# A change to a kernel

A Trainium2 kernel in raw Bass. Each change is traced through the code before it is run; then its result is given, and at the end why.

## The inputs

From the reference program:

~~~python
D_MODEL = 1024
BATCH = 1
SEQ = 256
DEPTH = 2
HEAD_DIM = 64
ROPE_THETA = 10000.0
NORM_EPS = 1e-6
Q_BLOCK = 128
NEG_INF = -1e30
NSA_Q_HEADS = 8
NSA_KV_HEADS = 2
NSA_GROUP = NSA_Q_HEADS // NSA_KV_HEADS
N_BRANCH = 3
CMP_LEN = 32
CMP_STRIDE = 16
CMP_HIDDEN = 256
SLC_LEN = 64
SLC_TOPN = 16
WIN_LEN = 512
FORCE_BONUS = 1e4
DIL_PAIRS = ((128, 1), (512, 4), (2048, 16))
DIL_N_GROUPS = len(DIL_PAIRS)
DIL_HEADS_PER_GROUP = 4
DIL_SLOT_HEADS = DIL_N_GROUPS * DIL_HEADS_PER_GROUP
DIL_MAX_WINDOW = max(w for w, _ in DIL_PAIRS)
SB_HEADS = D_MODEL // HEAD_DIM
D_FF = 2816
CONV_WIDTH = 3
NSA_Q_COLS = NSA_Q_HEADS * HEAD_DIM
NSA_KV_COLS = 2 * N_BRANCH * NSA_KV_HEADS * HEAD_DIM
NSA_GATE_COLS = NSA_Q_HEADS * N_BRANCH
DIL_COLS = 3 * DIL_SLOT_HEADS * HEAD_DIM
EVEN_IN = NSA_Q_COLS + NSA_KV_COLS + NSA_GATE_COLS + DIL_COLS
EVEN_OUT = NSA_Q_HEADS * HEAD_DIM + DIL_HEADS_PER_GROUP * HEAD_DIM
ODD_IN = 3 * SB_HEADS * HEAD_DIM
ODD_OUT = SB_HEADS * HEAD_DIM
def setup_inputs(seed: int = 0) -> dict:
    key = jax.random.key(seed)
    ks = jax.random.split(key, 13)
    n_even = (DEPTH + 1) // 2
    n_odd = DEPTH // 2
    f32 = jnp.float32
    def w(k, shape, fan_in):
        return jax.random.normal(k, shape, f32) * fan_in ** -0.5
    return {
        'x': jax.random.normal(ks[0], (BATCH, SEQ, D_MODEL), f32),
        'norm_g': 1.0 + 0.05 * jax.random.normal(ks[1], (DEPTH, 4, D_MODEL), f32),
        'even_w_in': w(ks[2], (n_even, D_MODEL, EVEN_IN), D_MODEL),
        'even_w_out': w(ks[3], (n_even, EVEN_OUT, D_MODEL), EVEN_OUT),
        'cmp_pe': 0.02 * jax.random.normal(ks[4], (n_even, 2, CMP_LEN, HEAD_DIM), f32),
        'cmp_w1': w(ks[5], (n_even, 2, CMP_LEN * HEAD_DIM, CMP_HIDDEN), CMP_LEN * HEAD_DIM),
        'cmp_w2': w(ks[6], (n_even, 2, CMP_HIDDEN, HEAD_DIM), CMP_HIDDEN),
        'odd_w_in': w(ks[7], (n_odd, D_MODEL, ODD_IN), D_MODEL),
        'odd_w_out': w(ks[8], (n_odd, ODD_OUT, D_MODEL), ODD_OUT),
        'ffn_w_up': w(ks[9], (DEPTH, D_MODEL, 2 * D_FF), D_MODEL),
        'ffn_conv_w': w(ks[10], (DEPTH, CONV_WIDTH, 2 * D_FF), CONV_WIDTH),
        'ffn_conv_b': 0.02 * jax.random.normal(ks[11], (DEPTH, 2 * D_FF), f32),
        'ffn_w_down': w(ks[12], (DEPTH, D_FF, D_MODEL), D_FF),
    }
def setup_inputs(seed=0):
    import zlib
    import numpy as np
    out = dict(_drawn_inputs(seed))
    spreads = {}
    factors = {}
    for name, (base, spread) in spreads.items():
        noise = np.random.default_rng([zlib.crc32(name.encode()), seed]).standard_normal(out[name].shape)
        drawn = base * np.exp(spread * noise) if base else spread * noise
        out[name] = jnp.asarray(drawn.astype(out[name].dtype))
    for name, factor in factors.items():
        out[name] = (out[name] * factor).astype(out[name].dtype)
    return out
~~~

## The kernel

This version passes the check below. Parts that the changes do not touch are left out, as marked.

~~~python
from contextlib import ExitStack
import numpy as np
import concourse.bass as bass
from concourse import mybir
F32 = mybir.dt.float32
F32R = mybir.dt.float32r
BF16 = mybir.dt.bfloat16
U32 = mybir.dt.uint32
ALU = mybir.AluOpType
ACT = mybir.ActivationFunctionType
AX = mybir.AxisListType
P = 128
SEQ = 256
TT = SEQ // P
D = 1024
KT = D // P
HD = 64
EPS = 1e-6
NEG = -1e30
NSA_HEADS = 8
NSA_G = 2
NSA_PER = NSA_HEADS // NSA_G
BRANCH = 3
CMP_LEN = 32
CMP_STRIDE = 16
NC = (SEQ - CMP_LEN) // CMP_STRIDE + 1
# ... lines 27 to 29 left out
CMP_H = 256
CKT = CMP_LEN * HD // P
DIL = (1, 4, 16)
DIL_WINDOW = (128, 512, 2048)
NG = len(DIL)
SLOTS = 4
# ... lines 36 to 39 left out
SCALE = HD ** -0.5
BLK = 512
UNIT = 4 * BLK
RING = 4
LOOK = 2
UP_CHUNKS = 2 * FT * P // BLK
EVEN_KT = (NSA_HEADS + SLOTS) * HD // P
STAGES = [("in0", 7 * 2 + 4), ("out0", 2 * EVEN_KT // 4), ("up0", UP_CHUNKS * 2), ("down0", 2 * FT // 4),
          ("in1", 6 * 2), ("out1", 2 * KT // 4), ("up1", UP_CHUNKS * 2), ("down1", 2 * FT // 4)]
FIRST_UNIT = {}
NUNITS = 0
for _name, _n in STAGES:
    FIRST_UNIT[_name] = NUNITS
    NUNITS += _n
# ... lines 54 to 60 stand in the diff
        def sem(name):
            return ctx.enter_context(nc.semaphore(name))
        def sb(name, shape, dt=F32, c=ctx):
            return c.enter_context(nc.sbuf_tensor(name, shape, dt))
        h = sb("h", [P, TT, D])
        xn = sb("xn", [P, TT, D])
        xpair = sb("xpair", [P, KT, 2, SEQ], F32R)
        xhi, xlo = xpair[:, :, 0, :], xpair[:, :, 1, :]
        raw = sb("raw", [P, RING, UNIT])
        whi = sb("whi", [P, RING, UNIT], F32R)
        wlo = sb("wlo", [P, RING, UNIT], F32R)
        c_gpre = sb("c_gpre", [P, D])
        c_gpost = sb("c_gpost", [P, D])
        c_conv = sb("c_conv", [P, 2 * UP_CHUNKS * 4 * 4])
        c_rope = sb("c_rope", [P, 2, 2, TT, HD])
        c_ropec = sb("c_ropec", [2 * NC, 2, HD])
        c_cmask = sb("c_cmask", [P, 2, TT, NC])
        c_mask = sb("c_mask", [P, NG + 1, SEQ], BF16)
        c_identf = sb("c_identf", [P, P])
        c_identb = sb("c_identb", [P, P], BF16)
        c_tri = sb("c_tri", [P, 2, P])
        wg_parts = sb("wg_parts", [P, KT, 2 * CPAD], F32R)
        tri_r = wg_parts[:].rearrange("p k n -> p (k n)")[:, 0:2 * P].rearrange("p (a c) -> p a c", a=2)
        c_w2 = sb("c_w2", [P, 2, 2, HD])
        c_pe2 = sb("c_pe2", [P, 2, CKT])
# ... lines 86 to 91 stand in the diff
        qkT = sb("qkT", [P, 18, SEQ], F32, a)
        gates = sb("gates", [P, TT, NSA_HEADS * BRANCH], F32, a)
# ... lines 94 to 129 left out
        act_g = sb("act_g", [P, 2, 2, SEQ], F32, a)
        hidf = sb("hidf", [P, 2, 2, SEQ], F32, a)
# ... lines 132 to 146 stand in the diff
        post_sq, post_ms, post_rstd, post_yg, post_h = (
            sem(s) for s in ("post_sq", "post_ms", "post_rstd", "post_yg", "post_h"))
        in_free_act = sem("in_free_act")
        rope_parts, staged, turned, turned_out = sem("rope_parts"), sem("staged"), sem("turned"), sem("turned_out")
        wg_pad, wg_done, gate_ready, gate_out, gate_turned, gate_tanh, gate_done = (
            sem(s) for s in ("wg_pad", "wg_done", "gate_ready", "gate_out", "gate_turned", "gate_tanh", "gate_done"))
        x2_turned, x2_out, xb_pad, xb_sum, xb_hid, xb_split = (
            sem(s) for s in ("x2_turned", "x2_out", "xb_pad", "xb_sum", "xb_hid", "xb_split"))
        hid_out, hid_turned, hid_gelu, hid_spread = (
            sem(s) for s in ("hid_out", "hid_turned", "hid_gelu", "hid_spread"))
        cmp_ready, kc_prod, kc_rot, vc_out, kc_turned, kc_out = (
            sem(s) for s in ("cmp_ready", "kc_prod", "kc_rot", "vc_out", "kc_turned", "kc_out"))
# ... lines 159 to 179 left out
        ITEMS = [("dil", 2 * pair + e, t) for pair in range(SLOTS // 2) for t in reversed(range(TT)) for e in range(2)] + \
# ... lines 181 to 204 left out
        EVEN_END, ODD_END = ends(EVEN_STEPS, FIRST_UNIT["in0"]), ends(ODD_STEPS, FIRST_UNIT["in1"])
# ... lines 206 to 208 left out
        T_BANK = (4, 4, 4, 0)
        UP_BANK = (2, 6)
        def y_bank(p, t, c):
# ... lines 212 to 218 stand in the diff
            return slice(c * BLK, (c + 1) * BLK)
        def maps_of(n):
            return NG if ITEMS[n][0] == "dil" else 4
        def exps_until(n):
            return sum(1 if kind == "dil" else 4 for kind, _, _ in ITEMS[:n + 1])
        def coefs_until(n):
            return sum(1 if kind == "dil" else 2 for kind, _, _ in ITEMS[:n + 1])
        block = ctx.enter_context(nc.Block())
# ... lines 227 to 236 stand in the diff
                                     (tables_in, c_pe2[:], pe2), (late_in, c_w2[:], cmpw2),
                                     (late_in, c_ropec[:], ropec), (late_in, c_cmask[:], cmask),
                                     (late_in, c_rows[:], rows), (late_in, c_tri[:], tri), (late_in, c_conv[:], convw)):
                sp.dma_start(dst, src).then_inc(signal, 16)
            rounds = (NUNITS - RING) // RING
            with sp.Fori(0, rounds) as i:
                for s in range(RING):
                    sp.wait_ge(lo_done, RING * i + (s + 1))
                    sp.dma_start(raw[:, s, :], weights[bass.ds(RING * i + (RING + s), 1)]
                                 .rearrange("u p n -> (u p) n")).then_inc(raw_in[s], 16)
            for u in range(RING + rounds * RING, NUNITS):
                sp.wait_ge(lo_done, u - RING + 1)
                sp.dma_start(raw[:, u % RING, :], weights[u]).then_inc(raw_in[u % RING], 16)
            for t in range(TT):
                for c in range(2):
                    sp.wait_ge(post_h, 2 * (3 * TT + t) + c + 1)
                    sp.dma_start(out[t * P:(t + 1) * P, colhalf(c)], h[:, t, colhalf(c)]).then_inc(out_done, 16)
            sp.wait_ge(out_done, 16 * 2 * TT)
        @block.scalar
        def _(act):
# ... lines 257 to 264 stand in the diff
                if wait_used:
                    act.wait_ge(unit_used, at[0] - (RING - 1))
# ... lines 267 to 275 stand in the diff
            def split_ahead(u):
# ... lines 277 to 288 stand in the diff
                squares(p, 0)
                post_squares(p - 1, 1)
                pre_his(p, 0)
                squares(p, 1)
                pre_his(p, 1)
                if p < 3:
# ... lines 295 to 301 stand in the diff
                    act.wait_ge(pre_tr, 2 * (p * TT + t) + c + 1)
                    act.copy(xhi[:, 4 * c:4 * c + 4, t * P:(t + 1) * P],
                             ps[:, T_BANK[p] + 2 * t + c, :].rearrange("p (k c) -> p k c", c=P)).then_inc(pre_hi, 1)
            def post_squares(p, part):
                order = Y_ORDER[p]
                cut = 2 if p == 0 else 3
                for c, t in order[:cut] if part == 0 else order[cut:]:
                    act.wait_ge(y_done[t], 2 * p + c + 1)
                    act.activation(xn[:, t, colhalf(c)], ps[:, y_bank(p, t, c), :], ACT.Square,
                                   scale=D ** -0.5, accum_out=meanh[:, 1, t, c:c + 1]).then_inc(post_sq, 1)
# ... lines 312 to 327 stand in the diff
                act.wait_ge(it_max, n + 1)
                if n >= 3:
                    act.wait_ge(it_turned, n - 2)
                if kind == "dil":
                    act.activation(probs[:, s, 0:NG * w].rearrange("p (m c) -> p m c", c=w),
                                   psh[:, o:o + NG, 0:w], ACT.Exp, bias=stat[:, v, 0:1],
                                   accum_out=stat[:, v, 4:5]).then_inc(it_exp, 1)
                else:
                    for m in range(4):
                        act.activation(probs[:, s, m * w:(m + 1) * w], psh[:, o + m, 0:w], ACT.Exp,
                                       bias=stat[:, v, m:m + 1], accum_out=stat[:, v, 4 + m:5 + m]).then_inc(it_exp, 1)
# ... lines 339 to 344 left out
            def tile_hi(tile):
                act.wait_ge(it_pv, TILE_DONE[tile])
                act.copy(xhi[:, tile, :], ps[:, 6 + tile % 2, 0:SEQ]).then_inc(ot_hi, 1)
            u = FIRST_UNIT["in0"]
            for step in EVEN_STEPS:
# ... lines 350 to 356 left out
                if step == ("unit", 0, 0):
                    act.wait_ge(wg_in, 16)
                    act.wait_ge(wg_pad, 1)
# ... lines 360 to 377 stand in the diff
                        v = psh[par * HD:(par + 1) * HD, 12:16, :].rearrange("p k (m two) -> p k m two", two=2)
                        act.copy(x2[par * HD:(par + 1) * HD, :, :], v[:, :, :, par]).then_inc(x2_out, 1)
                elif step == ("unit", 1, 1):
                    act.wait_ge(xb_sum, 4)
                    act.wait_ge(xb_pad, 1)
                    act.copy(xb_parts[:, :, :, 0:2 * NC], xbf[:].rearrange("p a (k n) -> p a k n", k=CKT)).then_inc(xb_hid, 1)
                elif step[0] == "turn":
# ... lines 385 to 387 left out
                    act.copy(qkT[:, 4 * (c - 1):4 * (c - 1) + n, :], psh[:, 8:8 + n, :]).then_inc(turned_out, 1)
                elif step == ("cmp1", 1, 1):
                    act.wait_ge(unit_used, EVEN_END["cmp1", 1])
                    act.copy(hid[:], ps[0:2 * CPAD, 6:8, 0:CMP_H]).then_inc(hid_out, 1)
                elif step == ("hidT",):
                    act.wait_ge(hid_turned, 1)
                    act.activation(hidT[:], ps[:, 6, 0:4 * 2 * NC].rearrange("p (k n) -> p k n", k=4),
                                   ACT.Gelu_apprx_tanh).then_inc(hid_gelu, 1)
# ... lines 396 to 402 stand in the diff
                    it_probs(0)
                    it_probs(1)
# ... lines 405 to 411 stand in the diff
                    tile_hi(TILE_OUT[n])
                if n + 2 < NI:
# ... lines 414 to 421 left out
            def ffn(layer):
                pre(2 * layer + 1)
                act.wait_ge(late_in, 16 * LATE)
                act.preload_act_table_set("gelu_apprx_tanh_and_others")
                u0, k0 = FIRST_UNIT[f"up{layer}"], layer * UP_CHUNKS
                def identities(par, at, cofs):
                    b0 = up_bank(layer, par)
# ... lines 429 to 434 left out
                    for bank in range(2):
                        if not first:
                            act.wait_ge(up_sum, 2 * (at - 1) + (2 * layer * (UP_CHUNKS - 1) + bank + 1))
                        for m in (2 * bank, 2 * bank + 1):
                            act.activation(conv[:, par, m, :], ps[:, b0 + m, 0:SEQ], ACT.Identity,
                                           scale=c_conv[:, bass.ds(cofs + (4 * m + 2), 1)],
# ... lines 441 to 522 left out
        def _(dve):
            def split(slot, at):
                dve.wait_ge(hi_done, at + 1)
                dve.tensor_tensor(wlo[:, slot, :], raw[:, slot, :], whi[:, slot, :].bitcast(F32),
# ... lines 527 to 533 stand in the diff
                    dve.wait_ge(hi_done, u + 1)
                    dve.wait_ge(first_lo, before + 1)
                dve.tensor_tensor(wlo[:, slot, uhalf(i)], raw[:, slot, uhalf(i)], whi[:, slot, uhalf(i)].bitcast(F32),
                                  ALU.subtract).then_inc(lo_done if i else first_lo, 1)
            def split_ahead(u):
                v = u + LOOK
                if v < NUNITS:
                    split(v % RING, v)
            def pre_ms_of(p, t):
                dve.wait_ge(pre_sq, 2 * (p * TT + t + 1))
# ... lines 544 to 550 stand in the diff
                                             c_gpre[:, colhalf(c)], ALU.mult, ALU.mult).then_inc(pre_xn, 1)
# ... lines 552 to 558 stand in the diff
            def post_gain(p, c, t):
                dve.wait_ge(post_sq, 4 * p + Y_ORDER[p].index((c, t)) + 1)
                dve.tensor_tensor(xn[:, t, colhalf(c)], ps[:, y_bank(p, t, c), :], c_gpost[:, colhalf(c)],
                                  ALU.mult).then_inc(post_yg, 1)
            def post_ms_of(p, t):
                dve.wait_ge(post_sq, 4 * p + Y_ORDER[p].index((1, t)) + 1)
                dve.tensor_scalar(ms[:, 1, t:t + 1], meanh[:, 1, t, 0:1], meanh[:, 1, t, 1:2], EPS, ALU.add,
# ... lines 566 to 572 left out
            def junction(p):
# ... lines 574 to 588 left out
                if p < 3:
                    pre_los(p + 1, 0)
# ... lines 591 to 606 stand in the diff
                if c >= 2:
                    dve.wait_ge(staged, TT * (c - 1))
                parts = {1: [(0, 8, 0)], 2: [(0, 8, 0)], 3: [(0, 4, 0), (4, 8, 1)], 4: [(0, 8, 1)], 5: [(0, 4, 1)]}[c]
                for t in range(TT):
                    src = ps[:, bank + t, :].rearrange("p (h d) -> p h d", d=HD)
# ... lines 612 to 625 left out
            for step in EVEN_STEPS:
# ... lines 627 to 632 left out
                if step == ("unit", 0, 0):
                    dve.wait_ge(wg_done, 1)
                    dve.tensor_tensor(wg_parts[:, :, CPAD:CPAD + NSA_HEADS * BRANCH], c_wg[:],
                                      wg_parts[:, :, 0:NSA_HEADS * BRANCH].bitcast(F32), ALU.subtract).then_inc(wg_done, 1)
                elif step[0] == "unit" and step[2] == 1 and 2 <= step[1] <= 5:
                    rotate(step[1])
# ... lines 639 to 644 stand in the diff
                    dve.tensor_tensor(xb_parts[:, :, :, CPAD:CPAD + 2 * NC], xbf[:].rearrange("p a (k n) -> p a k n", k=CKT),
                                      xb_parts[:, :, :, 0:2 * NC].bitcast(F32), ALU.subtract).then_inc(xb_split, 1)
                elif step == ("gateT",):
                    dve.wait_ge(gate_tanh, 1)
                    dve.tensor_scalar(gates[:], gates[:], 0.5, 0.5, ALU.mult, ALU.add).then_inc(gate_done, 1)
                elif step == ("x2T",):
# ... lines 651 to 660 left out
                elif step == ("hidT",):
                    dve.wait_ge(hid_gelu, 1)
                    dve.wait_ge(vc_zero, 1)
                    for k in range(2):
                        src = hidT[:, 2 + k, :].rearrange("p (g n) -> p g n", g=2)
# ... lines 666 to 669 left out
                elif step == ("cmp2",):
# ... lines 671 to 673 left out
                    src = ps[0:2 * NC, 7, 0:HD]
# ... lines 675 to 847 left out
            def sb_softplus(n, hd):
                sp = sb_sp[:, n % 3, hd]
# ... lines 850 to 859 left out
            for step in ODD_STEPS:
                if step[0] == "unit":
# ... lines 862 to 870 left out
                    if step[1] in ODD_TILE and step[2] == 1:
                        c = step[1]
                        dve.wait_ge(unit_used, ODD_END["unit", c])
                        b0 = 4 * (c % 2)
                        dve.tensor_scalar(qkT[:, ODD_TILE[c]:ODD_TILE[c] + 4, :], psh[:, b0:b0 + 4, :],
                                          SCALE if c % 2 else 1.0, None, ALU.mult).then_inc(turned_out, 1)
# ... lines 877 to 886 left out
            plain_stage("out1")
            junction(2)
# ... lines 889 to 896 stand in the diff
                ins = pool.memset(wg_parts[:, :, o + NSA_HEADS * BRANCH:o + CPAD].bitcast(F32), 0.0)
            ins.then_inc(wg_pad, 1)
            def power(p, which, t, ready, done):
                pool.wait_ge(ready, TT * p + t + 1)
# ... lines 901 to 908 stand in the diff
                ins = pool.memset(xb_parts[:, :, :, o:o + 2].bitcast(F32), 0.0)
            ins.then_inc(xb_pad, 1)
# ... lines 911 to 947 left out
            def sb_split(n, hd):
# ... lines 949 to 953 left out
                pool.tensor_tensor(sb_splo[:, n % 2, hd], sb_sp[:, n % 3, hd], sb_sphi[:, n % 2, hd].bitcast(F32),
                                   ALU.subtract).then_inc(sb_spl, 1)
# ... lines 956 to 959 left out
            ffn(1)
        @block.tensor
# ... lines 962 to 968 stand in the diff
            def three(out, s_hi, s_lo, m_hi, m_lo, start, stop, shared=False):
                pe.matmul(out, s_hi, m_hi, start=start, stop=False, skip_group_check=shared)
                pe.matmul(out, s_hi, m_lo, start=False, stop=False, skip_group_check=shared)
                return pe.matmul(out, s_lo, m_hi, start=False, stop=stop, skip_group_check=shared)
            def tile_block(slot, b, kt, ohi, olo, t, out, start, stop):
                cols, tok = slice(b * BLK, (b + 1) * BLK), slice(t * P, (t + 1) * P)
                return three(out, ohi[:, kt, tok], olo[:, kt, tok], whi[:, slot, cols], wlo[:, slot, cols], start, stop)
# ... lines 976 to 986 left out
            def channel_blocks(slot, par, half):
                for m in range(4):
                    for b in range(4):
                        kt = 4 * half + b
                        cols = slice(b * BLK + m * P, b * BLK + (m + 1) * P)
                        ins = three(psh[:, 4 * par + m, :], whi[:, slot, cols], wlo[:, slot, cols],
                                    xhi[:, kt, :], xlo[:, kt, :], kt == 0 and m % 2 == 0, kt == KT - 1, True)
                ins.then_inc(unit_used, 1)
            def channel_unit(u, par, half):
                pe.wait_ge(lo_done, u + 1)
                channel_blocks(u % RING, par, half)
            def first_units(u0, p, bank=0, tile_ready=None):
                def products(x, w, u, blocks, t):
                    for b in blocks:
                        kt = 4 * (u - u0) + b
                        ins = pe.matmul(ps[:, bank + t, :], x[:, kt, t * P:(t + 1) * P],
                                        w[:, u % RING, b * BLK:(b + 1) * BLK], start=kt == 0 and x is xhi and w is whi,
# ... lines 1004 to 1029 stand in the diff
                    ins = low(u0 + 1, t)
                    if t == TT - 1:
# ... lines 1032 to 1037 stand in the diff
                    c, kt, u, b = blk // kts, blk % kts, u0 + blk // 4, blk % 4
                    if b == 0 or blk == first:
                        pe.wait_ge(lo_done, u + 1)
                    if ready is not None and c == 0:
                        ready(kt, tiles)
                    for t in tiles:
                        ins = tile_block(u % RING, b, kt, ohi, olo, t, ps[:, y_bank(p, t, c), :], kt == 0, kt == kts - 1)
                        if kt == kts - 1:
                            ins.then_inc(y_done[t], 1)
                    if b == 3 and tiles[-1] == TT - 1:
                        if kt == kts - 1:
                            pe.wait_ge(y_done[TT - 1], 2 * p + c + 1)
                            pe.sem_inc(unit_used, 1)
                        else:
                            ins.then_inc(unit_used, 1)
            def out_proj(name, p, kts, ohi, olo, first, ready=None):
                tail = 2 * kts - 8
# ... lines 1055 to 1062 stand in the diff
                if n >= 2:
                    pe.wait_ge(it_exp, exps_until(n - 1))
                for g in range(NG):
                    for e in range(2):
                        hd = g * SLOTS + ITEMS[n + e][1]
                        rows = slice(HD * e, HD * e + HD)
# ... lines 1069 to 1077 left out
            def nsa_qk(n):
                _, j, t = ITEMS[n]
                o, w = s_half(n), P * (t + 1)
                tok = slice(t * P, (t + 1) * P)
# ... lines 1082 to 1084 left out
                for g in range(NSA_G):
                    rows = slice(g * HD, (g + 1) * HD)
# ... lines 1087 to 1126 left out
            def dil_values(n):
                t = ITEMS[n][2]
                o = tile_out(n, n + 1)
                for m in range(NG):
                    for kt in range(t + 1):
                        k = m * (t + 1) + kt
                        for e in range(2):
                            v0 = V_DIL + (m * SLOTS + ITEMS[n + e][1]) * HD
# ... lines 1135 to 1138 left out
            def nsa_values(n):
                _, j, t = ITEMS[n]
# ... lines 1141 to 1143 left out
                for br in range(2):
                    for kt in range(t + 1):
                        for g in range(NSA_G):
                            k, v0 = (2 * g + br) * (t + 1) + kt, (V_SLC, V_WIN)[br] + g * HD
# ... lines 1148 to 1152 left out
            for step in EVEN_STEPS:
# ... lines 1154 to 1156 left out
                if step[0] == "unit":
                    c, half = step[1:]
                    if c >= 2 and half == 0:
                        if c == 2:
                            pe.wait_ge(in_free_act, 1)
# ... lines 1162 to 1167 left out
                            pe.wait_ge(cs_step, 1)
                            in_unit(u, 6, half)
# ... lines 1170 to 1176 stand in the diff
                    for kt in range(KT):
                        for part in (xhi, xlo):
                            ins = pe.matmul(ps[0:2 * CPAD, 7, 0:SEQ], wg_parts[:, kt, :], part[:, kt, :],
                                            start=kt == 0 and part is xhi, stop=kt == KT - 1 and part is xlo)
                    ins.then_inc(gate_ready, 1)
                elif step == ("gateT",):
                    pe.wait_ge(gate_out, 1)
                    pe.wait_ge(late_in, 16 * LATE)
# ... lines 1185 to 1189 left out
                elif step == ("x2T",):
                    pe.wait_ge(in_free_act, 1)
                    pe.wait_ge(gate_out, 1)
                    for kg in range(4):
                        for t in range(TT):
                            src = xn[:, 0, t * BLK + kg * P:t * BLK + (kg + 1) * P]
# ... lines 1196 to 1209 left out
                elif step[0] == "cmp1":
# ... lines 1211 to 1215 left out
                    for b in range(8):
                        kt = 8 * half + b
                        cols = slice(b * CMP_H, (b + 1) * CMP_H)
# ... lines 1219 to 1410 left out
def lay_out(x, norm_g, even_w_in, even_w_out, cmp_pe, cmp_w1, cmp_w2, odd_w_in, odd_w_out, ffn_w_up, ffn_conv_w,
# ... lines 1412 to 1432 left out
    c1 = cmp_w1[0].reshape(2, 2, 8, P, CMP_H).transpose(0, 1, 3, 2, 4).reshape(4, P, UNIT)
# ... lines 1434 to 1439 left out
    weights = np.concatenate([in0[:5], c1[:1], in0[5:6], c1[1:2], in0[6:7], c1[2:3], in0[7:8], c1[3:], in0[8:], blocks_out(w_out0), up(0),
# ... lines 1441 to 1443 left out
    wgate = w[:, gate0:dil0].reshape(KT, P, NSA_HEADS * BRANCH).transpose(1, 0, 2)
    cmpw2 = cmp_w2[0].reshape(2, 2, P, HD).transpose(2, 0, 1, 3)
    pe2 = cmp_pe[0].reshape(2, CKT, 2, HD).transpose(2, 3, 0, 1).reshape(P, 2, CKT)
    gpre = norm_g[:, 0::2].reshape(4, D)
    gpost = norm_g[:, 1::2].reshape(4, D)
    taps = np.concatenate([ffn_conv_w, ffn_conv_b[:, None]], axis=1)
    convw = taps.reshape(2, 4, 2, UP_CHUNKS, 2, P).transpose(5, 0, 3, 2, 4, 1).reshape(P, -1)
# ... lines 1451 to 1456 left out
    rope = np.stack([tab * f32(SCALE), tab], axis=1)
    ends = np.arange(NC) * CMP_STRIDE + CMP_LEN - 1
    ropec = np.tile(rotary(ends), (1, 2, 1)).transpose(1, 0, 2)
    seen = ends[None, :] <= np.arange(SEQ)[:, None]
    cmask = np.stack([np.where(seen, 0.0, NEG), seen]).reshape(2, TT, P, NC).transpose(2, 0, 1, 3)
    t, k = P + np.arange(P)[:, None], np.arange(SEQ)[None, :]
    ok = [(k <= t) & (t - k <= win) & ((t - k) % dil == 0) for win, dil in zip(DIL_WINDOW, DIL)]
    ok.append(np.arange(P)[:, None] < np.arange(SEQ)[None, :])
    masks = np.where(np.stack(ok, 1), 0.0, NEG)
    tri = -np.stack([np.arange(P)[:, None] >= np.arange(P)[None, :], np.ones((P, P))], 1)
    row = np.arange(P)[:, None]
    pairsum = (row % CPAD == np.arange(2 * NC)[None, :]) & (row < 2 * CPAD)
# ... lines 1469 to 1476 stand in the diff
    from concourse.bass_utils import run_bass_kernel_spmd
    arrays = lay_out(**{n: np.asarray(v) for n, v in inputs.items()})
    nc = bacc.Bacc("TRN2", target_bir_lowering=False, num_devices=1)
    args = {n: nc.dram_tensor(f"in_{n}", v.shape, mybir.dt.from_np(v.dtype), kind="ExternalInput").ap()
            for n, v in arrays.items()}
    out = nc.dram_tensor("out_0", (SEQ, D), F32, kind="ExternalOutput").ap()
    build(nc, out=out, **args)
    r = run_bass_kernel_spmd(nc, [{f"in_{n}": v for n, v in arrays.items()}], core_ids=[0])
    return r.results[0]["out_0"].reshape(1, SEQ, D)
~~~

## The check

Each version is built for the chip and then run in the instruction-level simulator with its race detector on. The run must end, and the outputs must be finite and agree with the reference within bounds. A version can fail by a data race, a semaphore race, a deadlock, NaN or inf, wrong values, a read of memory that it has not written, or a refusal by the build. The simulator fills memory that was never written with NaN and refuses most reads of bytes that still belong to an earlier tile. The race detector takes semaphore waits and drains, with what follows from them, as order. Queue order serves between TensorE's matmuls and transposes, except in the row-tile case below; on another engine it does not order a compute instruction's write after an earlier compute instruction's read, whatever the distance. It also counts as data races, when nothing orders them, two engines on one PSUM bank and 32-partition quadrant, reads included; two matmuls from different row tiles of one tiling mode into one bank and quadrant; and two Pool instructions in which different Q7 cores both read or both write the same 16 partitions, the cores being counted from each operand's start partition. A wait on an engine's compute instruction covers its earlier compute instructions. Most reads of SBUF or PSUM bytes last written under another tensor's name are refused, padding included.

## Change 1, to the kernel above

~~~diff
--- before.py
+++ after.py
@@ -54,7 +54,7 @@
 TQ, TDQ, TDK, TSLC, TWIN = 0, 4, 10, 16, 17
 V_KC, V_VC, V_SLC, V_WIN, V_DIL = 0, 128, 256, 384, 512
 TABLES, LATE = 3, 6
-def build(nc, x, weights, wgate, cmpw2, pe2, gpre, gpost, convw, rope, ropec, cmask, rows, masks, identf, tri,
+def build(nc, x, weights, wgate, cmpw2, pe2, gpre, gpost, convw, rope, ropec, cmask, rows, masks, gcol, tri,
           out):
     ctx = ExitStack()
     with ctx:
@@ -86,6 +86,8 @@
         meanh = sb("meanh", [P, 2, TT, 2])
         ms = sb("ms", [P, 2, TT])
         rstd = sb("rstd", [P, 2, TT])
+        rstdh = sb("rstdh", [P, TT])
+        c_gcol = sb("c_gcol", [P, KT])
         mhalf = sb("mhalf", [P, 1])
         a = ctx.enter_context(ExitStack())
         vbuf = sb("vbuf", [P, TT, 1280], F32, a)
@@ -132,15 +134,29 @@
         ps = ctx.enter_context(nc.psum_tensor("ps", [P, 8, BLK], F32))
         psq = ps[:, :, :].rearrange("p b (q c) -> p (b q) c", c=P)
         psh = ps[:, :, :].rearrange("p b (q c) -> p (b q) c", c=SEQ)
-        ident_in, gpre_in, gpost_in, wg_in, tables_in, late_in = (
-            sem(s + "_in") for s in ("ident", "gpre", "gpost", "wg", "tables", "late"))
+        HALVED = 2
+        PIECES = [(0, 0, 1), (0, 1, 2), (0, 2, 4), (1, 0, 2), (1, 2, 4)]
+        SPLIT_ONCE = sum(1 for _, _, b1 in PIECES if b1 < 4)
+        def piece_of(i):
+            u, b0, b1 = PIECES[i]
+            return u, slice(b0 * BLK, b1 * BLK), b1 == 4
+        def pieces_until(i):
+            return sum(1 for _, _, b1 in PIECES[:i + 1] if b1 < 4)
+        def normed_until(p, t):
+            return 2 * ((p - 1) * TT + t)
+        ROW_K, ROW_T0, ROW_T1 = 4, 5, 6
+        gcol_in, gpre_in, gpost_in, wg_in, tables_in, late_in = (
+            sem(s + "_in") for s in ("gcol", "gpre", "gpost", "wg", "tables", "late"))
         x_in = [sem(f"x_in{t}") for t in range(TT)]
         out_done = sem("out_done")
         raw_in = [sem(f"raw_in{s}") for s in range(RING)]
-        first_in = [sem(f"first_in{i}") for i in range(4)]
+        first_in = [sem(f"first_in{i}") for i in range(len(PIECES))]
         first_hi, first_lo = sem("first_hi"), sem("first_lo")
         hi_done, lo_done, unit_used = sem("hi_done"), sem("lo_done"), sem("unit_used")
         half_set, mask_cast = sem("half_set"), sem("mask_cast")
+        warm_set, ident_zero, ident_set = sem("warm_set"), sem("ident_zero"), sem("ident_set")
+        row_gain, row_hi, row_lo, half_rstd, rope_set = (
+            sem(s) for s in ("row_gain", "row_hi", "row_lo", "half_rstd", "rope_set"))
         pre_sq, pre_ms, pre_rstd, pre_xn, pre_tr, pre_hi, pre_lo = (
             sem("pre_" + s) for s in ("sq", "ms", "rstd", "xn", "tr", "hi", "lo"))
         y_done = [sem(f"y_done{t}") for t in range(TT)]
@@ -212,7 +228,6 @@
             return 2 * (1 - t) + c if p == 0 else (0, 2, 4)[p - 1] + 2 * t + c
         def up_bank(layer, par):
             return 4 * ((par + 1 - layer) % 2)
-        HALVED = 2
         def uhalf(i):
             return slice(i * UNIT // 2, (i + 1) * UNIT // 2)
         def colhalf(c):
@@ -227,10 +242,11 @@
         @block.sync
         def _(sp):
             sp.dma_start(h[:, 0, :], x[0:P, :]).then_inc(x_in[0], 16)
-            for u in range(HALVED):
-                for i in range(2):
-                    sp.dma_start(raw[:, u, uhalf(i)], weights[u, :, uhalf(i)]).then_inc(first_in[2 * u + i], 16)
-            sp.dma_start(h[:, 1, :], x[P:2 * P, :]).then_inc(x_in[1], 16)
+            for i in range(len(PIECES)):
+                u, cols, done = piece_of(i)
+                sp.dma_start(raw[:, u, cols], weights[u, :, cols]).then_inc(first_in[i], 16)
+                if u == 0 and done:
+                    sp.dma_start(h[:, 1, :], x[P:2 * P, :]).then_inc(x_in[1], 16)
             for u in range(HALVED, RING):
                 sp.dma_start(raw[:, u, :], weights[u]).then_inc(raw_in[u], 16)
             for signal, dst, src in ((wg_in, c_wg[:], wgate), (tables_in, mask_f, masks), (tables_in, c_rope[:], rope),
@@ -257,8 +273,7 @@
             def load_gain(dst, src, p, signal):
                 act.dma_start(dst[:], src[p:p + 1, :].partition_broadcast(P)
                               .rearrange("p a n -> p (a n)")).then_inc(signal, 16)
-            load_gain(c_gpre, gpre, 0, gpre_in)
-            act.dma_start(c_identf[:], identf).then_inc(ident_in, 16)
+            act.dma_start(c_gcol[:], gcol).then_inc(gcol_in, 16)
             act.preload_act_table_set("gelu_apprx_tanh_and_others")
             def split(slot, at, wait_used):
                 act.wait_ge(raw_in[slot], 16 * (at[1] - (1 if slot < HALVED else 0)))
@@ -267,9 +282,7 @@
                 act.copy(whi[:, slot, :], raw[:, slot, :]).then_inc(hi_done, 1)
             def split_half(u, i):
                 slot = u % RING
-                if u < HALVED:
-                    act.wait_ge(first_in[2 * u + i], 16)
-                elif i == 0:
+                if i == 0:
                     act.wait_ge(raw_in[slot], 16 * (u // RING + 1 - (1 if slot < HALVED else 0)))
                     act.wait_ge(unit_used, u - (RING - 1))
                 act.copy(whi[:, slot, uhalf(i)], raw[:, slot, uhalf(i)]).then_inc(hi_done if i else first_hi, 1)
@@ -277,12 +290,27 @@
                 v = u + LOOK
                 if v < NUNITS:
                     split(v % RING, (v, v // RING + 1), v >= RING)
+            def split_piece(i):
+                u, cols, done = piece_of(i)
+                act.wait_ge(first_in[i], 16)
+                act.copy(whi[:, u, cols], raw[:, u, cols]).then_inc(hi_done if done else first_hi, 1)
+            def row_squares(t, c):
+                act.wait_ge(x_in[t], 16)
+                act.activation(vbuf[:, t, colhalf(c)], h[:, t, colhalf(c)], ACT.Square, scale=D ** -0.5,
+                               accum_out=meanh[:, 0, t, c:c + 1]).then_inc(pre_sq, 1)
+            def row_block_hi(k):
+                if k == 0:
+                    act.wait_ge(gcol_in, 16)
+                    act.wait_ge(pre_tr, 1)
+                act.activation(xhi[:, k, 0:P], psq[:, 4 * T_BANK[0] + k, :], ACT.Identity,
+                               scale=c_gcol[:, k:k + 1]).then_inc(row_hi, 1)
+            def row_half_hi(t, c):
+                act.wait_ge(row_gain, 2 * t + c)
+                act.copy(xhi[:, 4 * c:4 * c + 4, t * P:(t + 1) * P],
+                         xn[:, t, colhalf(c)].rearrange("p (k c) -> p k c", c=P)).then_inc(row_hi, 1)
             def squares(p, t):
                 for c in range(2):
-                    if p == 0:
-                        act.wait_ge(x_in[t], 16)
-                    else:
-                        act.wait_ge(post_h, 2 * ((p - 1) * TT + t) + c + 1)
+                    act.wait_ge(post_h, 2 * ((p - 1) * TT + t) + c + 1)
                     act.activation(xn[:, t, colhalf(c)], h[:, t, colhalf(c)], ACT.Square, scale=D ** -0.5,
                                    accum_out=meanh[:, 0, t, c:c + 1]).then_inc(pre_sq, 1)
             def pre(p):
@@ -295,7 +323,7 @@
                     next_gpre(p)
                 load_gain(c_gpost, gpost, p, gpost_in)
             def next_gpre(p):
-                act.wait_ge(pre_xn, 2 * TT * (p + 1))
+                act.wait_ge(pre_xn, normed_until(p + 1, 0))
                 load_gain(c_gpre, gpre, p + 1, gpre_in)
             def pre_his(p, t):
                 for c in range(2):
@@ -312,16 +340,29 @@
             def plain_stage(name, ahead=0):
                 for u in range(FIRST_UNIT[name] + ahead, FIRST_UNIT[name] + dict(STAGES)[name]):
                     split_ahead(u)
-            squares(0, 0)
-            split_half(0, 0)
-            pre_his(0, 0)
-            split_half(0, 1)
-            split_half(1, 0)
-            split_half(1, 1)
-            squares(0, 1)
-            pre_his(0, 1)
-            next_gpre(0)
+            row_block_hi(0)
+            row_block_hi(1)
+            split_piece(0)
+            split_piece(1)
+            row_block_hi(2)
+            row_block_hi(3)
+            split_piece(2)
+            row_half_hi(0, 1)
+            row_squares(0, 0)
+            split_piece(3)
+            row_half_hi(1, 0)
+            split_piece(4)
+            row_half_hi(1, 1)
+            row_squares(0, 1)
+            row_squares(1, 0)
+            row_squares(1, 1)
+            load_gain(c_gpre, gpre, 1, gpre_in)
             load_gain(c_gpost, gpost, 0, gpost_in)
+            def values_out(v0, bank, c0, c1):
+                for t in range(TT):
+                    ins = act.activation(vbuf[:, t, v0:v0 + c1 - c0], ps[:, bank + t, c0:c1], ACT.Identity,
+                                         scale=rstd[:, 0, t:t + 1])
+                ins.then_inc(in_free_act, 1)
             def it_probs(n):
                 kind, _, t = ITEMS[n]
                 s, w, o, v = n % 3, P * (t + 1), s_half(n), n % 4
@@ -360,18 +401,22 @@
                     act.copy(wg_parts[:, :, 0:NSA_HEADS * BRANCH], c_wg[:]).then_inc(wg_done, 1)
                 elif step == ("unit", 0, 1):
                     act.wait_ge(unit_used, EVEN_END["unit", 0])
+                    act.wait_ge(pre_rstd, TT)
                     for t in range(TT):
                         src = ps[:, t, 0:4 * HD].rearrange("p (k d) -> p k d", d=HD).unsqueeze(2)
-                        act.copy(xn[:, 0, t * BLK:(t + 1) * BLK].rearrange("p (k e d) -> p k e d", e=2, d=HD),
-                                 src.to_broadcast([P, 4, 2, HD]))
-                    act.copy(vbuf[:, :, V_SLC:BLK], ps[:, 0:2, V_SLC:BLK]).then_inc(in_free_act, 1)
+                        act.activation(xn[:, 0, t * BLK:(t + 1) * BLK].rearrange("p (k e d) -> p k e d", e=2, d=HD),
+                                       src.to_broadcast([P, 4, 2, HD]), ACT.Identity, scale=rstd[:, 0, t:t + 1])
+                    values_out(V_SLC, 0, V_SLC, BLK)
                 elif step == ("gate",):
                     act.wait_ge(gate_ready, 1)
                     act.copy(gatesT, ps[0:2 * CPAD, 7, 0:SEQ]).then_inc(gate_out, 1)
                 elif step == ("gateT",):
                     act.wait_ge(gate_turned, 1)
-                    act.activation(gates[:], ps[:, 4, 0:TT * NSA_HEADS * BRANCH].rearrange("p (t c) -> p t c", t=TT),
-                                   ACT.Tanh, scale=0.5).then_inc(gate_tanh, 1)
+                    act.wait_ge(half_rstd, 1)
+                    n = NSA_HEADS * BRANCH
+                    for t in range(TT):
+                        ins = act.activation(gates[:, t, :], ps[:, 4, t * n:(t + 1) * n], ACT.Tanh, scale=rstdh[:, t:t + 1])
+                    ins.then_inc(gate_tanh, 1)
                 elif step == ("x2T",):
                     act.wait_ge(x2_turned, 1)
                     for par in range(2):
@@ -396,7 +441,7 @@
                 elif step == ("unit", 5, 1):
                     act.wait_ge(unit_used, EVEN_END["unit", 5])
                     act.wait_ge(rope_parts, TT * 5)
-                    act.copy(vbuf[:, :, 512:768], ps[:, 2:4, 256:512]).then_inc(in_free_act, 1)
+                    values_out(V_DIL, 2, 256, BLK)
                 elif step == ("unit", 6, 1):
                     act.wait_ge(cs_step, 4)
                     act.activation(pcm[:, :, 0:NC], pcm[:, :, 0:NC], ACT.Exp).then_inc(cs_exp, 1)
@@ -405,7 +450,7 @@
             for n in range(NI + 2):
                 if n == 2:
                     act.wait_ge(unit_used, EVEN_END["unit", 6])
-                    act.copy(vbuf[:, :, 768:1280], ps[:, 6:8, :]).then_inc(in_free_act, 1)
+                    values_out(V_DIL + 256, 6, 0, BLK)
                 if n < NI:
                     it_turned_out(n)
                 if n in TILE_OUT:
@@ -527,7 +572,7 @@
                                   ALU.subtract).then_inc(lo_done, 1)
             def split_half(u, i):
                 slot = u % RING
-                before = u if u < HALVED else HALVED + u - (FIRST_UNIT["out0"] + LOOK)
+                before = SPLIT_ONCE + u - (FIRST_UNIT["out0"] + LOOK)
                 if i == 0:
                     dve.wait_ge(first_hi, before + 1)
                 else:
@@ -544,7 +589,7 @@
                 dve.tensor_scalar(ms[:, 0, t:t + 1], meanh[:, 0, t, 0:1], meanh[:, 0, t, 1:2], EPS, ALU.add,
                                   ALU.add).then_inc(pre_ms, 1)
             def pre_normed(p, t):
-                dve.wait_ge(gpre_in, 16 * (p + 1))
+                dve.wait_ge(gpre_in, 16 * p)
                 dve.wait_ge(pre_rstd, p * TT + t + 1)
                 for c in range(2):
                     dve.scalar_tensor_tensor(xn[:, t, colhalf(c)], h[:, t, colhalf(c)], rstd[:, 0, t:t + 1],
@@ -552,7 +597,7 @@
             def pre_los(p, t):
                 tok = slice(t * P, (t + 1) * P)
                 for c in range(2):
-                    dve.wait_ge(pre_hi, 2 * (p * TT + t) + c + 1)
+                    dve.wait_ge(pre_hi, normed_until(p, t) + c + 1)
                     dve.tensor_tensor(xlo[:, 4 * c:4 * c + 4, tok],
                                       ps[:, T_BANK[p] + 2 * t + c, :].rearrange("p (k c) -> p k c", c=P),
                                       xhi[:, 4 * c:4 * c + 4, tok].bitcast(F32), ALU.subtract).then_inc(pre_lo, 1)
@@ -591,16 +636,50 @@
                     pre_ms_of(p + 1, 1)
                     pre_normed(p + 1, 1)
                     pre_los(p + 1, 1)
+            def split_piece(i):
+                u, cols, done = piece_of(i)
+                if done:
+                    dve.wait_ge(hi_done, u + 1)
+                else:
+                    dve.wait_ge(first_hi, pieces_until(i))
+                dve.tensor_tensor(wlo[:, u, cols], raw[:, u, cols], whi[:, u, cols].bitcast(F32),
+                                  ALU.subtract).then_inc(lo_done if done else first_lo, 1)
+            def row_block_lo(k):
+                if k == 0:
+                    dve.wait_ge(gcol_in, 16)
+                    dve.wait_ge(pre_tr, 1)
+                dve.wait_ge(row_hi, k + 1)
+                dve.scalar_tensor_tensor(xlo[:, k, 0:P], psq[:, 4 * T_BANK[0] + k, :], c_gcol[:, k:k + 1],
+                                         xhi[:, k, 0:P].bitcast(F32), ALU.mult, ALU.subtract).then_inc(row_lo, 1)
+            def row_half_gain(t, c):
+                dve.wait_ge(pre_tr, 2 * t + c + 1)
+                dve.tensor_tensor(xn[:, t, colhalf(c)].rearrange("p (k c) -> p k c", c=P),
+                                  ps[:, T_BANK[0] + 2 * t + c, :].rearrange("p (k c) -> p k c", c=P),
+                                  c_gcol[:, 4 * c:4 * c + 4].unsqueeze(2).to_broadcast([P, 4, P]),
+                                  ALU.mult).then_inc(row_gain, 1)
+            def row_half_lo(t, c):
+                dve.wait_ge(row_gain, 2 * t + c)
+                dve.wait_ge(row_hi, ROW_K + 2 * t + c)
+                tok = slice(t * P, (t + 1) * P)
+                dve.tensor_tensor(xlo[:, 4 * c:4 * c + 4, tok], xn[:, t, colhalf(c)].rearrange("p (k c) -> p k c", c=P),
+                                  xhi[:, 4 * c:4 * c + 4, tok].bitcast(F32), ALU.subtract).then_inc(row_lo, 1)
+            row_block_lo(0)
+            row_block_lo(1)
+            split_piece(0)
+            split_piece(1)
+            row_block_lo(2)
+            row_block_lo(3)
+            row_half_gain(0, 1)
+            split_piece(2)
+            row_half_lo(0, 1)
+            row_half_gain(1, 0)
+            split_piece(3)
+            row_half_gain(1, 1)
+            row_half_lo(1, 0)
+            split_piece(4)
+            row_half_lo(1, 1)
             pre_ms_of(0, 0)
-            pre_normed(0, 0)
-            split_half(0, 0)
-            pre_los(0, 0)
-            split_half(0, 1)
-            split_half(1, 0)
-            split_half(1, 1)
             pre_ms_of(0, 1)
-            pre_normed(0, 1)
-            pre_los(0, 1)
             def rotate(c):
                 bank = 2 * (c % 2)
                 dve.wait_ge(unit_used, EVEN_END["unit", c])
@@ -639,6 +718,7 @@
                 elif step == ("unit", 2, 0):
                     dve.wait_ge(tables_in, 16 * TABLES)
                     dve.wait_ge(mask_cast, 1)
+                    dve.wait_ge(rope_set, TT)
                     rotate(1)
                 elif step == ("unit", 1, 1):
                     dve.wait_ge(xb_hid, 1)
@@ -889,8 +969,13 @@
             ffn(1)
         @block.gpsimd
         def _(pool):
+            pool.memset(c_mask[:, 0:2, :], 0.0).then_inc(warm_set, 1)
             pool.memset(mhalf[:], -0.5).then_inc(half_set, 1)
+            pool.memset(c_identf[:], 0.0).then_inc(ident_zero, 1)
             pool.wait_ge(half_set, 1)
+            pool.wait_ge(ident_zero, 1)
+            pool.affine_select(c_identf[:], c_identf[:], [[-1, P]], ALU.not_equal, 1.0, base=0,
+                               channel_multiplier=1).then_inc(ident_set, 1)
             pool.sem_inc(up_free, 1)
             pool.sem_inc(up_hf, 1)
             for o in (0, CPAD):
@@ -901,8 +986,14 @@
                 pool.tensor_tensor(rstd[:, which, t:t + 1], ms[:, which, t:t + 1], mhalf[:], ALU.pow).then_inc(done, 1)
             for t in range(TT):
                 power(0, 0, t, pre_ms, pre_rstd)
-            pool.wait_ge(ident_in, 16)
+            pool.wait_ge(pre_rstd, TT)
+            pool.tensor_scalar(rstdh[:], rstd[:, 0, :], 0.5, None, ALU.mult).then_inc(half_rstd, 1)
             pool.wait_ge(tables_in, 16 * TABLES)
+            for t in range(TT):
+                pool.tensor_scalar(c_rope[:, :, :, t, :], c_rope[:, :, :, t, :], rstd[:, 0, t:t + 1], None,
+                                   ALU.mult).then_inc(rope_set, 1)
+            pool.wait_ge(ident_set, 1)
+            pool.wait_ge(pre_tr, TT + 1)
             pool.tensor_copy(c_mask[:], mask_f)
             pool.tensor_copy(c_identb[:], c_identf[:]).then_inc(mask_cast, 1)
             for o in (2 * NC, CPAD + 2 * NC):
@@ -962,7 +1053,7 @@
         def _(pe):
             def pre(p, t):
                 for c in range(2):
-                    pe.wait_ge(pre_xn, 2 * (p * TT + t) + c + 1)
+                    pe.wait_ge(pre_xn, normed_until(p, t) + c + 1)
                     for k in range(4 * c, 4 * c + 4):
                         ins = pe.transpose(psq[:, 4 * T_BANK[p] + 8 * t + k, :], xn[:, t, k * P:(k + 1) * P], c_identf[:])
                     ins.then_inc(pre_tr, 1)
@@ -1004,26 +1095,16 @@
                                         stop=kt == KT - 1 and x is xlo)
                     return ins
                 def high(u, blocks, t):
-                    pe.wait_ge(pre_hi, 2 * (p * TT + t) + u - u0 + 1)
+                    pe.wait_ge(pre_hi, normed_until(p, t) + u - u0 + 1)
                     return products(xhi, whi, u, blocks, t)
                 def low(u, t):
-                    pe.wait_ge(pre_lo, 2 * (p * TT + t) + u - u0 + 1)
+                    pe.wait_ge(pre_lo, normed_until(p, t) + u - u0 + 1)
                     return products(xlo, whi, u, range(4), t)
                 for t in range(TT):
                     for u in (u0, u0 + 1):
-                        if p == 0 and t == 0:
-                            pe.wait_ge(first_hi, u + 1)
-                            high(u, (0, 1), t)
-                            pe.wait_ge(first_lo, u + 1)
-                            products(xhi, wlo, u, (0, 1), t)
-                            pe.wait_ge(hi_done, u + 1)
-                            high(u, (2, 3), t)
-                            pe.wait_ge(lo_done, u + 1)
-                            products(xhi, wlo, u, (2, 3), t)
-                        else:
-                            pe.wait_ge(lo_done, u + 1)
-                            high(u, range(4), t)
-                            products(xhi, wlo, u, range(4), t)
+                        pe.wait_ge(lo_done, u + 1)
+                        high(u, range(4), t)
+                        products(xhi, wlo, u, range(4), t)
                     low(u0, t)
                     if t == 0:
                         pre(p, 1)
@@ -1032,6 +1113,62 @@
                         ins.then_inc(unit_used, 2)
                     elif tile_ready is not None:
                         ins.then_inc(tile_ready, 1)
+            def rows_turned(t):
+                pe.wait_ge(x_in[t], 16)
+                for c in range(2):
+                    for k in range(4 * c, 4 * c + 4):
+                        ins = pe.transpose(psq[:, 4 * T_BANK[0] + 8 * t + k, :], h[:, t, k * P:(k + 1) * P], c_identf[:])
+                    ins.then_inc(pre_tr, 1)
+            def keep_warm(count):
+                zeros = c_mask[:, 0:2, :].rearrange("p m c -> p (m c)")
+                for _ in range(count):
+                    pe.matmul(ps[:, 7, 0:3 * P], zeros[:, 0:P], zeros[:, 0:3 * P], start=True, stop=True)
+            def row_units():
+                def products(x, w, kts, t, start=False, stop=False):
+                    for kt in kts:
+                        u, b = kt // 4, kt % 4
+                        ins = pe.matmul(ps[:, t, :], x[:, kt, t * P:(t + 1) * P], w[:, u, b * BLK:(b + 1) * BLK],
+                                        start=start and kt == kts[0], stop=stop and kt == kts[-1])
+                    return ins
+                def kts_of(i):
+                    u, b0, b1 = PIECES[i]
+                    return range(4 * u + b0, 4 * u + b1)
+                def high(i):
+                    kts = kts_of(i)
+                    if piece_of(i)[2]:
+                        pe.wait_ge(hi_done, PIECES[i][0] + 1)
+                    else:
+                        pe.wait_ge(first_hi, pieces_until(i))
+                    pe.wait_ge(row_hi, min(kts[-1] + 1, ROW_T0))
+                    products(xhi, whi, kts, 0, i == 0)
+                    pe.wait_ge(row_lo, min(kts[-1] + 1, ROW_T0))
+                    products(xlo, whi, kts, 0)
+                def low(i):
+                    if piece_of(i)[2]:
+                        pe.wait_ge(lo_done, PIECES[i][0] + 1)
+                    else:
+                        pe.wait_ge(first_lo, pieces_until(i))
+                    products(xhi, wlo, kts_of(i), 0, stop=i == len(PIECES) - 1)
+                for i in range(2):
+                    high(i)
+                    low(i)
+                high(2)
+                rows_turned(1)
+                low(2)
+                high(3)
+                pe.wait_ge(row_hi, ROW_T1)
+                products(xhi, whi, range(0, 4), 1, True)
+                products(xhi, wlo, range(0, 4), 1)
+                low(3)
+                pe.wait_ge(row_lo, ROW_T1)
+                products(xlo, whi, range(0, 4), 1)
+                high(4)
+                low(4)
+                pe.wait_ge(row_hi, ROW_T1 + 1)
+                products(xhi, whi, range(4, 8), 1)
+                products(xhi, wlo, range(4, 8), 1)
+                pe.wait_ge(row_lo, ROW_T1 + 1)
+                products(xlo, whi, range(4, 8), 1, stop=True).then_inc(unit_used, 2)
             def out_blocks(name, p, kts, ohi, olo, first, last, ready=None, tiles=range(TT)):
                 u0 = FIRST_UNIT[name]
                 for blk in range(first, last):
@@ -1055,8 +1192,11 @@
                 out_blocks(name, p, kts, ohi, olo, first, tail, ready)
                 for t in range(TT):
                     out_blocks(name, p, kts, ohi, olo, max(first, tail), 2 * kts, ready, (t,))
-            pe.wait_ge(ident_in, 16)
-            pre(0, 0)
+            pe.wait_ge(warm_set, 1)
+            keep_warm(8)
+            pe.wait_ge(ident_set, 1)
+            rows_turned(0)
+            keep_warm(5)
             def dil_qk(n):
                 t = ITEMS[n][2]
                 w, tok = P * (t + 1), slice(t * P, (t + 1) * P)
@@ -1170,7 +1310,7 @@
                     elif c > 0:
                         in_unit(u, 2 * (c % 2), half)
                     elif half == 1:
-                        first_units(u - 1, 0)
+                        row_units()
                     u += 1
                 elif step == ("gate",):
                     pe.wait_ge(wg_done, 2)
@@ -1469,8 +1609,7 @@
     rows = np.concatenate([row // NCP == np.arange(CM)[None, :], pairsum], axis=1)
     arrays = dict(x=x.reshape(SEQ, D), weights=weights, wgate=wgate, cmpw2=cmpw2, pe2=pe2, gpre=gpre, gpost=gpost,
                   convw=convw, rope=rope.astype(f32), ropec=ropec.astype(f32), cmask=cmask.astype(f32), rows=rows.astype(f32),
-                  masks=masks.astype(f32), identf=np.eye(P, dtype=f32),
-                  tri=tri.astype(f32))
+                  masks=masks.astype(f32), gcol=gpre[0].reshape(KT, P).T, tri=tri.astype(f32))
     return {n: np.ascontiguousarray(v) for n, v in arrays.items()}
 def kernel(**inputs):
     import concourse.bacc as bacc
~~~

### Trace

1. Hunks, in order.
- `identf` input replaced by `gcol`; new `rstdh` [P,2], `c_gcol` [P,8].
- `PIECES` (five loads, `SPLIT_ONCE` = 3), `normed_until`, new semaphores; `first_in` has 5.
- Sync: loads by piece; `x_in[1]` after piece 2.
- Scalar: loads `gcol`; new `split_piece`, `row_squares` (into `vbuf`), `row_block_hi` (reads `psq[:, 16+k]`), `row_half_hi`; new opening order; `values_out` and gates scaled by `rstd`/`rstdh`.
- Vector: `before`, `gpre_in`, `pre_hi` counts rebased; new `split_piece`, `row_block_lo` (reads `psq[:, 16+k]`), `row_half_gain`, `row_half_lo`; `rope_set` wait.
- Pool: builds `c_identf`, zeroes `c_mask[:, 0:2]`, writes `rstdh`, scales `c_rope`.
- Tensor: counts rebased; `rows_turned` (banks 4–7), `keep_warm` (bank 7), `row_units` (banks 0, 1).
- Host: `gcol=gpre[0].reshape(KT, P).T`.

2. Banks of the transposes. `psq` cuts each 512-column bank into four 128-column blocks, so index i lies in bank i//4. `T_BANK[0]` = 4. `rows_turned(0)`: k = 0..3 gives indices 16..19, bank 4, then `pre_tr` = 1; k = 4..7 gives bank 5, `pre_tr` = 2. `rows_turned(1)`: indices 24..31, banks 6 and 7, `pre_tr` = 3, 4. All four blocks read by `row_block_hi(k)` and `row_block_lo(k)`, k = 0..3, share bank 4 on all 128 partitions.

3. Scalar side of bank 4. Program order: `row_block_hi(0)` waits `gcol_in` ≥ 16 and `pre_tr` ≥ 1, reads `psq[:, 16, :]`, raises `row_hi` to 1. `row_block_hi(1)` has no wait, since the waits stand under `if k == 0`; it reads `psq[:, 17, :]` and raises `row_hi` to 2. Then `split_piece(0)` and `(1)` wait on `first_in[0]`, `first_in[1]` only. `row_block_hi(2)` and `(3)` read indices 18 and 19 with no wait, `row_hi` = 3, 4.

4. Vector side of bank 4. `row_block_lo(0)` waits `gcol_in`, `pre_tr` ≥ 1 and `dve.wait_ge(row_hi, k + 1)` = 1, then reads `psq[:, 16, :]`. `row_block_lo(1)` waits `row_hi` ≥ 2 and reads index 17; k = 2 waits 3; k = 3 waits 4.

5. Are the two readers kept apart? Take `row_block_lo(0)` (Vector, bank 4) and `row_block_hi(1)` (Scalar, bank 4). Vector's wait for `row_hi` ≥ 1 orders it after `row_block_hi(0)` alone. For the reverse order Scalar would need a wait on something Vector raised; before `row_block_hi(1)` it has waited on `gcol_in` (a DMA) and `pre_tr` (TensorE, itself behind `warm_set`, `ident_set`, `x_in[0]`). No `row_lo` wait occurs on Scalar. Both instructions become free when `row_block_hi(0)` ends. The Trainium skill, "PSUM — Partial Sum Buffer", states that a ScalarE read and a VectorE read on one bank and quadrant collide even at disjoint columns, and the check counts such a pair as a data race. The same holds for `lo(0)` and `lo(1)` against `hi(2)` and `hi(3)`, and `lo(2)` against `hi(3)`: the waits between them on Scalar are DMA waits. The old `pre_los` waited `pre_hi` for a copy that took the whole bank in one instruction; cutting the bank into four blocks loses that. These pairs are unordered on every schedule.

6. Does anything fail earlier? Pool opening. `c_mask[:, 0:2, :]` is 512 bf16 columns; `keep_warm` reads `zeros[:, 0:P]` and `zeros[:, 0:384]` after `pe.wait_ge(warm_set, 1)`, output 384 fp32 within bank 7. `affine_select` waits `ident_zero`; input and output start at partition 0, so each core keeps its partitions. If the fill goes where the predicate is false, p − j ≠ 0 keeps 0 and the diagonal gets 1.0; the Trainium skill does not say how the instruction is defined. `rows_turned(0)` follows `pe.wait_ge(ident_set, 1)` and `x_in[0]`.

7. Is `c_mask` overwritten under `keep_warm(5)`? `pool.wait_ge(pre_tr, TT + 1)` = 3 is raised by `rows_turned(1)`, which comes after both `keep_warm` calls; a wait on an engine's compute instruction covers its earlier compute instructions. Bank 7 is next written by TensorE in queue order, full 128-row matmuls, and first read by `row_half_gain(1, 1)` at `pre_tr` ≥ 4.

8. Piece counts. `pieces_until` gives 1, 2, 2, 3, 3; pieces 0, 1, 3 raise `first_hi` to 1, 2, 3; pieces 2, 4 raise `hi_done` to 1, 2. Vector and TensorE wait on those numbers, and `first_lo`/`lo_done` mirror them. `before` starts from 3, matching three early increments. `lo_done` ≥ 1 comes from piece 2, after pieces 0 and 1 on Vector, so the refill of `raw[:, 0]` is covered.

9. Row counts. `row_gain`: (0,1) → 1, (1,0) → 2, (1,1) → 3, equal to `2 * t + c`. `row_hi` after the halves: 5, 6, 7, equal to `ROW_K + 2 * t + c`. TensorE `high(i)` waits 1, 2, 4, 5, 5; tile 1 waits 6 and 7. Banks 5, 6, 7 are read by Vector alone here, after `pre_tr` ≥ 2, 3, 4.

10. Cycles? `rows_turned(1)` needs `high(2)`: `hi_done` 1, `row_hi` 4, `row_lo` 4, none behind `pre_tr` 3. Vector `row_half_gain(1, 0)` then runs, Scalar `row_half_hi(1, 0)` follows its `split_piece(3)`, `high(3)` needs `row_lo` 5, raised before. Vector `split_piece(4)` needs `hi_done` 2, which Scalar raises after `row_half_hi(1, 0)`. Each wait is reachable.

11. Rebased counts. With p = 0 gone, `pre_xn`, `pre_hi`, `pre_lo` start at p = 1: `normed_until(1, 0)` = 0, `next_gpre(1)` waits 4, `gpre_in` 16 at p = 1 is the load of row 1. `pre_sq` reaches 4 through four `row_squares`, and `pre_tr` is 4 before p = 1, as the unchanged `pre_his` formula expects.

12. Later overwrites. At ("unit", 0, 1) Scalar writes `xn[:, 0]` and `vbuf` after `unit_used`, raised behind `row_lo` ≥ 7, and after `pre_rstd` ≥ 2, which follows `pre_sq` 4; both the Vector reads of `xn` and the squares into `vbuf` are covered. `c_rope` scaling follows `pre_rstd` and `tables_in`, and `rotate(1)` waits `rope_set` 2. `values_out(V_DIL, 2, 256, BLK)` gives 512:768 and the next 768:1280, as before. The body of `rotate` and the allocation behind `vbuf`'s scope are partly left out.

13. Weighing. The counts close, no cycle appears, and the rsqrt factor is moved consistently onto values, gates and rope tables as far as the printed lines go. One fault is certain on every schedule and is met in the first instructions: `row_block_hi(1)` on Scalar and `row_block_lo(0)` on Vector read PSUM bank 4 with no order between them. A build refusal of a new operand would come earlier, but no printed operand breaks a stated rule. The forecast is a data race, as a bank conflict on bank 4.

Verdict before the run: it fails with a data race (chance of passing: 5 in 100).

### Result

The version failed with a data race.

~~~text
PsumBankConflict: PSUM bank conflict (core 0): DVE READ(ps) and the earlier Activation READ(ps) both use PSUM bank 4, partitions 0-31, and nothing orders them: the earlier instruction is Activation instruction #7 and engine DVE is only synchronized with Activation instructions through #2.
Prior Instruction I-146 : ACT Activation out=[dt.float32r@xpair_set+1536:[[4096, 128], [1, 128]]] in=[dt.float32@ps_set+2432:[[4096, 128], [1, 128]], 0, dt.float32@c_gcol_set+3:[[8, 128], [1, 1]], 0] func=ActivationFunctionType.Identity  update:S[row_hi]++1
Current Instruction I-1168 : DVE TensorScalarPtr wait:S[row_hi]>=1 out=[dt.float32r@xpair_set+256:[[4096, 128], [1, 128]]] in=[dt.float32@ps_set+2048:[[4096, 128], [1, 128]], dt.float32@c_gcol_set:[[8, 128], [1, 1]], dt.float32@xpair_set:[[4096, 128], [1, 128]]] op0=AluOpType.mult reverse0=False op1=AluOpType.subtract reverse1=False apply_transpose=False is_tensor_scalar_addr=False is_scalar_tensor_tensor=True is_tensor_tensor_scan=False negate_second_output=False  update:S[row_lo]++1
~~~

## Trying a fix

Step 5 found this fault. Activation instruction #7, reading `ps` at 2432, is `row_block_hi(1)`; the DVE read at 2048, waiting `row_hi` >= 1, is `row_block_lo(0)`. Scalar needs a `row_lo` wait before every block after the first, which also covers the other pairs step 5 lists.

~~~diff
--- before.py
+++ after.py
@@ -303,4 +303,6 @@
                     act.wait_ge(gcol_in, 16)
                     act.wait_ge(pre_tr, 1)
+                else:
+                    act.wait_ge(row_lo, k)
                 act.activation(xhi[:, k, 0:P], psq[:, 4 * T_BANK[0] + k, :], ACT.Identity,
                                scale=c_gcol[:, k:k + 1]).then_inc(row_hi, 1)
~~~

With the patch `row_block_hi(k)` follows `row_block_lo(k - 1)`, and `row_block_lo(k)` already follows `row_block_hi(k)`, so the reads of bank 4 alternate. No cycle arises: Scalar splits pieces 0 and 1 before it waits for `row_lo` 2, and Vector needs only `first_hi` 2 before block 2. All `row_lo` increments come from Vector in order. The remaining risk is a second fault in left-out lines, such as another use of `vbuf`, `c_rope` or the storage of `mask_f`. Chance of passing: 82 in 100.

The patched version passed the check.

The run confirms that the added `row_lo` wait orders the pairs on bank 4; the patched version was not run on a chip. It cures the fault and gives up the overlap of a Scalar block with the previous Vector block; a bank for each block would keep it. The try misread the message: `ps` at 2432 with `c_gcol_set+3` is `row_block_hi(3)`. "needs only `first_hi` 2" leaves out that `row_block_lo(2)` itself waits for `row_hi` 3, which `row_block_hi(2)` raises after its wait for `row_lo` 2.

## Why change 1 failed

The rule, from the Trainium skill, "PSUM — Partial Sum Buffer": two engines may not use one PSUM bank and quadrant unordered, reads included, even at disjoint columns.

Before the change, `pre_los` was protected because its `pre_hi` wait followed one Scalar copy of the whole bank.

A chip would be harmed: by that page, overlapping reads raise `PSUM_COLLISION` (status 1004) and mostly return wrong data (not run).

The trace in hindsight. Step 5 decided it. Steps 5 and 13 led with `row_block_hi(1)` against `row_block_lo(0)`; the message names `row_block_hi(3)` against `row_block_lo(0)`, a pair that step 5 also listed. The patched version orders all of these pairs. It keeps the `affine_select`, the counts of steps 8 to 11 and the scaling of step 12, so in the simulator the doubt of step 6 and the possible build refusal of step 13 are settled. Step 8's "`before` starts from 3" rested on left-out call sites, and step 12 on the left-out body of `rotate`.

To carry over. When the accesses of two engines to a PSUM bank are cut into column blocks, map every block to its bank and test each instruction of one engine against all of the other engine's accesses to that bank and quadrant; a wait of the second engine for block k orders it after the first engine's blocks up to k, and not against the later ones.
